# A change to a kernel

A Trainium2 kernel in Tile. Each change is traced through the code before it is run; then its result is given, and at the end why.

## The inputs

From the reference program:

~~~python
D_MODEL = 1024
BATCH = 1
SEQ = 512
DEPTH = 2
GRID_W = 64
D_MIX = D_MODEL
ATTN_WIDTH = D_MIX // 2
SSD_WIDTH = D_MIX - ATTN_WIDTH
HEAD_DIM = 64
N_Q_HEADS = ATTN_WIDTH // HEAD_DIM
N_KV_HEADS = 2
KV_WIDTH = N_KV_HEADS * HEAD_DIM
Q_BLOCK = 128
ROPE_THETA = 10000.0
ROPE_AXIS_DIM = HEAD_DIM // 2
SSD_HEAD_DIM = 64
SSD_HEADS = SSD_WIDTH // SSD_HEAD_DIM
SSD_GROUPS = 2
D_STATE = 128
D_CONV = 5
CONV_PAD = D_CONV // 2
CHUNK = 128
CONV_CH = SSD_WIDTH + 2 * SSD_GROUPS * D_STATE
DT_MIN = 0.001
DT_MAX = 0.1
D_IN_PROJ = ATTN_WIDTH + 2 * KV_WIDTH + SSD_WIDTH + CONV_CH + 2 * SSD_HEADS
D_FF = -(-8 * D_MODEL // (3 * 256)) * 256
EPS = 1e-6
DEPTH_2 = 1
HG_HEADS = 8
HG_HEAD_DIM = 128
HG_WIDTH = HG_HEADS * HG_HEAD_DIM
HG_CHUNK = 64
LRU_WIDTH = D_MODEL
LRU_HEADS = 8
LRU_HEAD_DIM = LRU_WIDTH // LRU_HEADS
LRU_CONV = 4
LRU_C = 8.0
CONV_WIDTH = D_MODEL
CONV_KERNEL = 31
N_BRANCH = 3
D_FF_2 = 2816
_first_inputs = second_inputs
_narrow_inputs = second_inputs
def setup_inputs(seed=0):
    out = dict(first_inputs(seed))
    for name, value in second_inputs(seed + 1).items():
        if name != "x":
            out[name + "_2"] = value
    return out
def setup_inputs(seed=0):
    import zlib
    import numpy as np
    out = dict(_drawn_inputs(seed))
    spreads = {}
    factors = {'q_norm_w': 8.0,
     'k_norm_w': 8.0,
     'cv_dw_b_2': 3.15,
     'cv_ln_g_2': 5.155,
     'cv_ln_b_2': 5.108}
    for name, (base, spread) in spreads.items():
        noise = np.random.default_rng([zlib.crc32(name.encode()), seed]).standard_normal(out[name].shape)
        drawn = base * np.exp(spread * noise) if base else spread * noise
        out[name] = __import__('jax').numpy.asarray(drawn.astype(out[name].dtype))
    for name, factor in factors.items():
        out[name] = (out[name] * factor).astype(out[name].dtype)
    return out
~~~

## The kernel

This version passes the check below. Parts that the changes do not touch are left out, as marked.

~~~python
import math
from contextlib import ExitStack
import numpy as np
import concourse.bass as bass
import concourse.tile as tile
from concourse import mybir
from concourse._compat import with_exitstack
F32 = mybir.dt.float32
F32R = mybir.dt.float32r
U8 = mybir.dt.uint8
AF = mybir.ActivationFunctionType
ALU = mybir.AluOpType
AX = mybir.AxisListType
PSUM = bass.MemoryType.PSUM
P = 128
T = 512
D = 1024
KD = D // P
NCH = T // P
FF = 2816
NF = FF // P
DEPTH = 2
LEVELS = (16, 8, 4, 2, 1)
class VecLayout:
    def __init__(self):
        self.at = {}
        self.n = 0
    def add(self, name, cols):
        assert name not in self.at
        self.at[name] = self.n
        self.n += cols
def vec_layout():
    v = VecLayout()
    for i in range(DEPTH):
        v.add(f"nm{i}", 8)
        v.add(f"nf{i}", 8)
        v.add(f"cw{i}", 40)
        v.add(f"cb{i}", 8)
        v.add(f"sn{i}", 4)
        v.add(f"ds{i}", 4)
        v.add(f"qn{i}", 1)
        v.add(f"kn{i}", 1)
    v.add("fn", 8)
    v.add("ng1", 8)
    v.add("nm", 8)
    v.add("ng2", 8)
    v.add("nl", 8)
    v.add("bin", 88)
    v.add("hgn", 1)
    v.add("lcw", 32)
    v.add("lcb", 8)
    v.add("lgb", 16)
    v.add("lam", 8)
    v.add("dww", 31 * 8)
    v.add("dwb", 8)
    v.add("lng", 8)
    v.add("lnb", 8)
    return v
VL = vec_layout()
W1 = ((10, 80), (9, 140), (0, 121), (83, 100), (115, 178), (141, 201), (0, 13))
W2 = ((0, 20), (15, 363), (0, 300), (150, 190), (363, 450), (450, 632), (50, 300), (300, 580),
      (580, 610), (560, 640), (640, 680))
def weave(*streams):
    ev = []
    for n, (_, steps, b, e) in enumerate(streams):
        ev += [(b + (e - b) * (k + 0.5) / steps, n) for k in range(steps)]
    for _, n in sorted(ev):
        next(streams[n][0], None)
    for g, *_ in streams:
        for _ in g:
            pass
@with_exitstack
def emit(ctx, tc, a, stages=None):
    nc = tc.nc
    V, S, G, PE = nc.vector, nc.scalar, nc.gpsimd, nc.tensor
    cp = ctx.enter_context(tc.tile_pool(name="const", bufs=1))
    xp = ctx.enter_context(tc.tile_pool(name="xres", bufs=8))
    wp = ctx.enter_context(tc.tile_pool(name="w", bufs=3))
    tp = ctx.enter_context(tc.tile_pool(name="t", bufs=70))
    pp = ctx.enter_context(tc.tile_pool(name="pad", bufs=3))
    sp = ctx.enter_context(tc.tile_pool(name="small", bufs=2))
    pm = ctx.enter_context(tc.tile_pool(name="pm", bufs=4, space=PSUM))
    pa = ctx.enter_context(tc.tile_pool(name="pa", bufs=4, space=PSUM))
    def tt(name="t"):
        return tp.tile([P, T], F32, tag="t", name=name)
    def tr(name="tr"):
        return tp.tile([P, T], F32R, tag="t", name=name)
    def small(n, name, bufs=1):
        return sp.tile([P, n], F32, tag=name, name=name, bufs=bufs)
    def mmps(name="mm"):
        return pm.tile([P, T], F32, tag="mm", name=name)
    def axps(name="ax"):
        return pa.tile([P, T], F32, tag="ax", name=name)
    def f(t):
        return t.bitcast(F32)
    vec = cp.tile([P, VL.n], F32, name="vec")
    cst = cp.tile([P, 7 * P], F32, name="cst")
    ones = cp.tile([P, P], F32, name="ones")
    eps6 = cp.tile([P, 1], F32, name="eps6")
    eps5 = cp.tile([P, 1], F32, name="eps5")
    row1 = cp.tile([P, DEPTH * 32], F32, name="row1")
    def col(name, j=0):
        c = VL.at[name] + j
        return vec[:, c:c + 1]
    IDENT, BD, LE, GE, GT, LT = (cst[:, j * P:(j + 1) * P] for j in range(6))
    ahead = [1]
    def soon(n):
        return tc.high_priority(offset=n)
    def wload(ap, n):
        r = wp.tile([P, 1024], F32, tag="wr", name="wr", bufs=2)
# ... lines 111 to 116 left out
        h = wp.tile([P, 1024], F32R, tag="wh", name="wh")
        l = wp.tile([P, 1024], F32R, tag="wl", name="wl")
        with soon(ahead[0]):
            S.copy(h[:, :n], rv)
            V.tensor_sub(l[:, :n], rv, f(h[:, :n]))
        return h, l
    def mm3(ps, L, R, first, last):
        (lh, ll), (rh, rl) = L, R
        PE.matmul(ps, lhsT=lh, rhs=rh, start=first, stop=False)
        PE.matmul(ps, lhsT=lh, rhs=rl, start=False, stop=False)
        PE.matmul(ps, lhsT=ll, rhs=rh, start=False, stop=last)
    def blk(w, j):
        return tuple(t[:, j * P:(j + 1) * P] for t in w)
    def gemm(wap, xs, name="mm"):
        n = len(xs)
        ps = mmps(name)
        for k0 in range(0, n, 8):
            m = min(8, n - k0)
            w = wap if isinstance(wap, tuple) else wload(wap[:, k0:k0 + m], m * P)
            for j in range(m):
                mm3(ps, blk(w, j), xs[k0 + j], k0 + j == 0, k0 + j == n - 1)
        return ps
    def split_to(h, l, src, scale=None):
        if scale is None:
            S.copy(h, src)
            V.tensor_sub(l, src, f(h))
        else:
            S.activation(h, src, AF.Copy, scale=scale)
            V.scalar_tensor_tensor(l, src, scale, f(h), ALU.mult, ALU.subtract)
    def xsplit(src, scale=None):
        h, l = tr("xh"), tr("xl")
        split_to(h, l, src, scale)
        return h, l
    def rsqrt_of(dst, src, scale, eps, fine=False):
        ln = S.activation(dst, src, AF.Ln, scale=scale, bias=eps)
        if fine:
            fine_ln.append(ln)
        S.activation(dst, dst, AF.Exp, scale=-0.5)
    def ones_sum(tiles, lhsT=None):
        acc = tiles[0]
        if len(tiles) > 1:
            acc = tt("acc")
            V.tensor_add(acc, tiles[0], tiles[1])
            for s in tiles[2:]:
                V.tensor_add(acc, acc, s)
        ps = axps("sum")
        PE.matmul(ps, lhsT=ones if lhsT is None else lhsT, rhs=acc, start=True, stop=True)
        return ps, acc
    def sumsq(X):
        acc = tt("ssq")
        S.activation(acc, X[0], AF.Square)
        for x in X[1:]:
            s = tt("sq")
            S.activation(s, x, AF.Square)
            V.tensor_add(acc, acc, s)
        return acc
    def norm_stat(X):
        acc = sumsq(X)
        ps, _ = ones_sum([acc])
        rstd = tt("rstd")
        rsqrt_of(rstd, ps, 1.0 / D, eps6, True)
        return rstd, acc
    def token_stat(acc):
        rn = small(4, "rn")
        ps = axps("rn")
        for c in range(NCH):
            PE.matmul(ps[:, c:c + 1], lhsT=acc[:, c * P:(c + 1) * P], rhs=ones[:, 0:1],
                      start=True, stop=True)
        rsqrt_of(rn, ps[:, 0:4], 1.0 / D, eps6, True)
        return rn
    fine_ln = []
    nc.sync.dma_start(vec, a["vec"])
    first = wload(a["win0"][4], KD * P)
    X = []
    for k in range(KD):
        t = xp.tile([P, T], F32, tag="x", name="x")
        nc.sync.dma_start(t, a["xT"][k])
        X.append(t)
    nc.sync.dma_start(cst, a["cst"])
    nc.sync.dma_start(row1, a["row1"])
    V.memset(ones, 1.0)
    V.memset(eps6, 1e-6)
    V.memset(eps5, 1e-5)
    def add_x(d, ps):
        V.tensor_add(X[d], X[d], ps)
    def ffn(nw, gate, up, down, half_scale, fold=False):
        XS = [xsplit(X[k], nw(k)) for k in range(KD)]
        rstd, _ = norm_stat(X)
        if fold:
            rstd = folded(rstd)
        if half_scale:
            rs2 = tt("rs2")
            V.tensor_scalar_mul(rs2, rstd, 0.5)
        else:
            rs2 = rstd
        NH = NF // 2
        for hf in range(2):
            H = []
            for j in range(hf * NH, hf * NH + NH):
                pg = gemm(gate(j), XS)
                pu = gemm(up(j), XS)
                g = tt("g")
                V.tensor_mul(g, pg, rstd)
                S.activation(g, g, AF.Silu)
                V.tensor_mul(g, g, pu)
                h, l = tr("h"), tr("l")
                split_to(h, l, g)
                H.append((h, l))
            for d in range(KD):
                pd = gemm(down(d)[:, hf * NH:hf * NH + NH], H)
                t = tt("dn")
                V.tensor_mul(t, pd, rs2)
                V.tensor_add(X[d], X[d], t)
    def conv_taps(dst, pad, wname, bname, ntap, j, base=0):
        S.activation(dst, pad[:, base:base + T], AF.Identity,
                     scale=col(wname, j * ntap), bias=col(bname, j))
        for i in range(1, ntap):
            V.scalar_tensor_tensor(dst, pad[:, base + i:base + i + T], col(wname, j * ntap + i),
                                   dst, ALU.mult, ALU.add)
    SWAP = [(j + 16) % 32 for j in range(32)]
    def headnorm_rope(raw, w, cos, sin):
        s = tt("hsq")
        S.activation(s, raw, AF.Square)
        ps = axps("hss")
        PE.matmul(ps, lhsT=BD, rhs=s, start=True, stop=True)
        rsqrt_of(s, ps, 1.0 / 64, eps6)
        V.scalar_tensor_tensor(raw, raw, w, s, ALU.mult, ALU.mult)
        sh = tt("sh")
        V.stream_shuffle(sh, raw, SWAP)
        V.tensor_mul(raw, raw, cos)
        V.tensor_mul(sh, sh, sin)
        V.tensor_add(raw, raw, sh)
        return raw
    def layer1(i):
        XS = [xsplit(X[k], col(f"nm{i}", k)) for k in range(KD)]
        rstd, acc = norm_stat(X)
        rn = token_stat(acc)
        win = a[f"win{i}"]
        cos, sin = tt("cos"), tt("sin")
        nc.sync.dma_start(cos, a["cos"])
        nc.sync.dma_start(sin, a["sin"])
        KH = [tr("KH") for _ in range(2)]
        KL = [tr("KL") for _ in range(2)]
        QA = []
        wq8 = small(1, "wq8")
        V.tensor_scalar_mul(wq8, col(f"qn{i}"), 0.125)
        def keys():
            kr = tt("k")
            V.tensor_mul(kr, gemm(first if i == 0 else win[4], XS), rstd)
            yield
            kr = headnorm_rope(kr, col(f"kn{i}"), cos, sin)
            for g in range(2):
                own, oth = slice(64 * g, 64 * g + 64), slice(64 - 64 * g, 128 - 64 * g)
                for dst in (own, oth):
                    S.copy(KH[g][dst], kr[own])
                for dst in (own, oth):
                    V.tensor_sub(KL[g][dst], kr[own], f(KH[g][own]))
            yield
        def queries(j):
            qr = tt("q")
            V.tensor_mul(qr, gemm(win[j], XS), rstd)
            yield
            qr = headnorm_rope(qr, wq8, cos, sin)
            for hh in range(2):
                own, oth = slice(64 * hh, 64 * hh + 64), slice(64 - 64 * hh, 128 - 64 * hh)
                A = tr("QA")
                S.copy(A[own], qr[own])
                V.tensor_sub(A[oth], qr[own], f(A[own]))
                QA.append(A)
            yield
        vall = tt("VV")
        VV = [vall[:, c * P:(c + 1) * P] for c in range(NCH)]
        u = small(64, "u")
        uv = u.rearrange("p (d c h) -> p d c h", d=2, c=NCH)
        wv = []
        def values(c):
            if not wv:
                wv.extend(wload(a[f"wvdt{i}"][q], 4 * 144) for q in range(2))
            ps = axps("vdt")
            for k in range(KD):
                w = tuple(t[:, (k % 4) * 144:(k % 4) * 144 + 144] for t in wv[k // 4])
                xk = tuple(t[:, c * P:(c + 1) * P] for t in XS[k])
                mm3(ps[:, :144], xk, w, k == 0, k == KD - 1)
            r = rn[:, c:c + 1]
            S.activation(VV[c], ps[:, :P], AF.Copy, scale=r)
            V.scalar_tensor_tensor(uv[:, :, c, :], ps[:, P:144].rearrange("p (d h) -> p d h", d=2),
                                   r, row1[:, i * 32:i * 32 + 16].rearrange("p (d h) -> p d h", d=2),
                                   ALU.mult, ALU.add)
        MA = [tt("m") for _ in range(4)]
        def score(hd, c, Pn, sm):
            A, g = QA[hd], hd // 4
            ps = axps("s")
            sl = slice(c * P, (c + 1) * P)
            PE.matmul(ps, lhsT=A[:, sl], rhs=KH[g], start=True, stop=False)
            PE.matmul(ps, lhsT=A[:, sl], rhs=KL[g], start=False, stop=True)
            nm = small(1, "nm", 8)
            V.reduce_max(nm, ps, axis=AX.X, negate=True)
            p = tt("p")
            S.activation(p, ps, AF.Exp, bias=nm, accum_out=sm[:, c:c + 1])
            Pn.append(p)
        def turn(kt, Pn):
            ps = axps("pt")
            for c in range(NCH):
                PE.transpose(ps[:, c * P:(c + 1) * P], Pn[c][:, kt * P:(kt + 1) * P], IDENT)
            p = tt("pT")
            S.copy(p, ps)
            return p
        def weigh(j, kt, PT, sm, pav):
            v0 = 64 * (j // 2)
            for hh in range(2):
                PE.matmul(pav[64 * hh:64 * hh + 64], lhsT=VV[kt][:, v0:v0 + 64], rhs=PT[hh],
                          start=kt == 0, stop=kt == 3)
            if kt == 3:
                ps = axps("rs")
                for c in range(NCH):
                    for hh in range(2):
                        PE.matmul(ps[64 * hh:64 * hh + 64, c * P:(c + 1) * P],
                                  lhsT=sm[hh][:, c:c + 1].to_broadcast([P, 64]), rhs=IDENT,
                                  start=True, stop=True)
                S.copy(MA[j], ps)
                V.tensor_mul(MA[j], MA[j], pav)
        def attention():
            prev = wait = pav = None
            for j in range(5):
                Pn, sm = ([], []), [small(4, "sm", 4) for _ in range(2)]
                for c in range(NCH):
                    PT = []
                    for hh in range(2):
                        if prev is not None:
                            PT.append(turn(c, prev[0][hh]))
                        if j < 4:
                            score(2 * j + hh, c, Pn[hh], sm[hh])
                            if c == 3:
                                V.reciprocal(sm[hh], sm[hh])
                        if wait is not None and hh == 0:
                            if wait[1] == 0:
                                pav = axps("av")
                            weigh(*wait, pav)
                            wait = None
                        yield
                    if prev is not None:
                        wait = (j - 1, c, PT, prev[1])
                prev = (Pn, sm)
            weigh(*wait, pav)
            yield
        XBC, Z = [], []
        def convs():
            for j0 in range(0, 8, 2):
                js, pads, ts = (j0, j0 + 1), [], []
                for j in js:
                    ps = gemm(win[9 + j], XS)
                    pad = pp.tile([P, 544], F32, tag="pad", name="pad")
                    G.memset(pad[:, 0:2], 0.0)
                    G.memset(pad[:, 2 + T:4 + T], 0.0)
                    V.tensor_mul(pad[:, 2:2 + T], ps, rstd)
                    pads.append(pad)
                    if j == j0:
                        yield
                for j, pad in zip(js, pads):
                    t = tt("xbc")
                    S.activation(t, pad[:, 0:T], AF.Identity, scale=col(f"cw{i}", j * 5), bias=col(f"cb{i}", j))
                    ts.append(t)
                for n in range(1, 5):
                    for j, pad, t in zip(js, pads, ts):
                        V.scalar_tensor_tensor(t, pad[:, n:n + T], col(f"cw{i}", j * 5 + n), t,
                                               ALU.mult, ALU.add)
                for t in ts:
                    S.activation(t, t, AF.Silu)
                XBC.extend(ts)
                yield
        def zs():
            for j0 in (0, 2):
                for j in (j0, j0 + 1):
                    z = tt("z")
                    V.tensor_mul(z, gemm(win[5 + j], XS), rstd)
                    Z.append(z)
                    if j == j0:
                        yield
                for j in (j0, j0 + 1):
                    S.activation(Z[j], Z[j], AF.Silu)
                yield
        dt, ac, ex, coef = small(64, "dt"), small(64, "ac"), small(128, "ex"), small(64, "coef")
        def hcol(t, dr, c, h0, n):
            o = dr * 32 + c * 8 + h0
            return t[:, o:o + n]
        def steps_dt():
            e, d, q = small(64, "e"), small(64, "d"), small(64, "q")
            S.activation(e, u, AF.Abs)
            S.activation(e, e, AF.Exp, scale=-1.0)
            V.tensor_scalar_add(d, e, 2.0)
            V.reciprocal(d, d)
            V.tensor_mul(e, e, d)
            V.tensor_mul(d, e, e)
            V.tensor_scalar_mul(q, d, 1.0 / 17)
            for n in (15, 13, 11, 9, 7, 5, 3):
                V.scalar_tensor_tensor(q, q, 1.0 / n, d, ALU.add, ALU.mult)
            V.scalar_tensor_tensor(q, q, 1.0, e, ALU.add, ALU.mult)
            V.tensor_scalar(u, u, 0.0, 0.5, ALU.max, ALU.mult)
            V.tensor_add(u, u, q)
            V.tensor_scalar_mul(dt, u, 2.0)
            ea = small(16, "ea")
            S.activation(ea, row1[:, i * 32 + 16:i * 32 + 32], AF.Exp)
            V.tensor_scalar_mul(ea, ea, -1.0)
            for dr in range(2):
                V.tensor_mul(ac[:, dr * 32:dr * 32 + 32].rearrange("p (c h) -> p c h", c=NCH),
                             dt[:, dr * 32:dr * 32 + 32].rearrange("p (c h) -> p c h", c=NCH),
                             ea[:, dr * 8:dr * 8 + 8].unsqueeze(1).to_broadcast([P, NCH, 8]))
            ps = axps("pe")
            PE.matmul(ps[:, 0:32], lhsT=GT, rhs=ac[:, 0:32], start=True, stop=True)
            PE.matmul(ps[:, 32:64], lhsT=LT, rhs=ac[:, 32:64], start=True, stop=True)
            PE.matmul(ps[:, 64:128], lhsT=ones, rhs=ac, start=True, stop=True)
            S.activation(ex, ps[:, :128], AF.Exp)
            V.tensor_mul(coef, ex[:, :64], dt)
        XN, BN, HS, Y, mixed = [], [], {}, {}, [None] * 4
        def by_head(t):
            return t.rearrange("p (h e) -> p h e", h=4)
        def state(g, dr, c, prev):
            xw = tt("xw")
            V.tensor_mul(by_head(xw[:, :256]), by_head(XN[c][:, g * 256:g * 256 + 256]),
                         hcol(coef, dr, c, 4 * g, 4).unsqueeze(2).to_broadcast([P, 4, 64]))
            ps = axps("st")
            PE.matmul(ps[:, :256], lhsT=BN[g][:, c * P:(c + 1) * P], rhs=xw[:, :256],
                      start=True, stop=True)
            hs = xw[:, 256:512]
            if prev is None:
                S.copy(hs, ps[:, :256])
            else:
                V.tensor_mul(by_head(hs), by_head(prev),
                             hcol(ex, 2 + dr, c, 4 * g, 4).unsqueeze(2).to_broadcast([P, 4, 64]))
                V.tensor_add(hs, hs, ps[:, :256])
            HS[g, dr, c + 1 if dr == 0 else c - 1] = hs
            return hs
        def masked(src, keep_le, strict, name):
            t = tt(name)
            sg = 1 if keep_le else -1
            G.affine_select(out=by_head(t), in_=src.unsqueeze(2).to_broadcast([P, 4, P]),
                            pattern=[[0, 4], [-sg, P]], compare_op=ALU.is_gt if strict else ALU.is_ge,
                            fill=0.0, base=0, channel_multiplier=sg)
            return t
        def decay(g, c):
            Lf = masked(hcol(ac, 0, c, 4 * g, 4), True, True, "L")
            Lb = masked(hcol(ac, 1, c, 4 * g, 4), False, True, "L")
            Df = masked(hcol(dt, 0, c, 4 * g, 4), False, False, "dsel")
            Db = masked(hcol(dt, 1, c, 4 * g, 4), True, False, "dsel")
            pe = axps("E")
            for h in range(4):
                o = pe[:, h * P:(h + 1) * P]
                PE.matmul(o, lhsT=Lf[:, h * P:(h + 1) * P], rhs=LE, start=True, stop=False)
                PE.matmul(o, lhsT=Lb[:, h * P:(h + 1) * P], rhs=GE, start=False, stop=True)
            psc = axps("sc")
            sl = slice(c * P, (c + 1) * P)
            PE.matmul(psc[:, :P], lhsT=XBC[4 + g][:, sl], rhs=XBC[6 + g][:, sl], start=True, stop=True)
            V.tensor_add(Df, Df, Db)
            V.tensor_mul(by_head(Df), by_head(Df), psc[:, :P].unsqueeze(1).to_broadcast([P, 4, P]))
            W = Db
            S.activation(W, pe, AF.Exp)
            V.tensor_mul(W, W, Df)
            return W
        def inside(g, c, W):
            ps = axps("yd")
            for h in range(4):
                hd = 4 * g + h
                PE.matmul(ps[64 * (h % 2):64 * (h % 2) + 64, (h // 2) * P:(h // 2) * P + P],
                          lhsT=XN[c][:, hd * 64:hd * 64 + 64], rhs=W[:, h * P:(h + 1) * P],
                          start=True, stop=True)
            sl = slice(c * P, (c + 1) * P)
            for jj in range(2):
                j = 2 * g + jj
                if c == 0:
                    Y[j] = tt("y")
                V.scalar_tensor_tensor(Y[j][:, sl], XBC[j][:, sl], col(f"ds{i}", j),
                                       ps[:, jj * P:(jj + 1) * P], ALU.mult, ALU.add)
        def between(j, dr):
            g, jj = j // 2, j % 2
            c0 = 1 if dr == 0 else 0
            po, pr = axps("yo"), axps("rep")
            for c in range(c0, c0 + 3):
                ar = small(P, "ar", 4)
                V.tensor_copy(ar.rearrange("p (h e) -> p h e", h=2),
                              hcol(ac, dr, c, 2 * j, 2).unsqueeze(2).to_broadcast([P, 2, 64]))
                sl = slice(c * P, (c + 1) * P)
                PE.matmul(pr[:, sl], lhsT=ar, rhs=LE if dr == 0 else GE, start=True, stop=True)
                PE.matmul(po[:, sl], lhsT=HS[g, dr, c][:, jj * P:(jj + 1) * P],
                          rhs=XBC[6 + g][:, sl], start=True, stop=True)
            sl = slice(c0 * P, (c0 + 3) * P)
            er = tt("er")
            S.activation(er[:, sl], pr[:, sl], AF.Exp)
            V.tensor_mul(er[:, sl], er[:, sl], po[:, sl])
            V.tensor_add(Y[j][:, sl], Y[j][:, sl], er[:, sl])
            if dr == 1:
                V.tensor_mul(Y[j], Y[j], Z[j])
        def gnorm(g):
            js = (2 * g, 2 * g + 1)
            sq = [tt("ysq") for _ in js]
            for s_, j in zip(sq, js):
                S.activation(s_, Y[j], AF.Square)
            ps, _ = ones_sum(sq)
            rg = sq[0]
            rsqrt_of(rg, ps, 1.0 / 256, eps6)
            for j in js:
                V.tensor_mul(Y[j], Y[j], rg)
                mixed[j] = xsplit(Y[j], col(f"sn{i}", j))
        def ssd():
            for c in range(NCH):
                ps = axps("xn")
                for j in range(4):
                    PE.transpose(ps[:, j * P:(j + 1) * P], XBC[j][:, c * P:(c + 1) * P], IDENT)
                XN.append(tt("xn"))
                S.copy(XN[c], ps)
                if c % 2:
                    yield
            for g in range(2):
                ps = axps("bn")
                for c in range(NCH):
                    PE.transpose(ps[:, c * P:(c + 1) * P], XBC[4 + g][:, c * P:(c + 1) * P], IDENT)
                BN.append(tt("bn"))
                S.copy(BN[g], ps)
                yield
            side = []
            for g in range(2):
                def states(g=g):
                    prev = {0: None, 1: None}
                    for n in range(3):
                        for dr in range(2):
                            prev[dr] = state(g, dr, n if dr == 0 else 3 - n, prev[dr])
                        yield
                def ends(g=g):
                    for jj in range(2):
                        for dr in range(2):
                            between(2 * g + jj, dr)
                            yield
                    gnorm(g)
                    yield
                side.append((states(), ends()))
            W = None
            for n in range(9):
                if n < 8:
                    Wn = decay(n // 4, n % 4)
                    yield
                if n > 0:
                    inside((n - 1) // 4, (n - 1) % 4, W)
                W = Wn
                if n < 4:
                    next(side[0][0], None)
                else:
                    next(side[0][1], None)
                    next(side[1][0], None)
                yield
            for _ in side[1][1]:
                yield
        def out_half(part):
            ms = [xsplit(m) for m in MA] if part == 0 else mixed
            for dd in range(KD):
                add_x(dd, gemm(a[f"wout{i}"][dd][:, part:part + 4], ms))
                yield
        def prep():
            k, q = keys(), queries(0)
            next(k)
            yield
            next(q)
            yield
            next(k)
            values(0)
            values(1)
            yield
            next(q)
            values(2)
            values(3)
            yield
            steps_dt()
            yield
        def more_queries():
            for j in range(1, 4):
                yield from queries(j)
        weave((prep(), 5, *W1[6]), (more_queries(), 6, *W1[0]), (attention(), 41, *W1[1]), (convs(), 8, *W1[2]),
              (zs(), 4, *W1[3]), (ssd(), 27, *W1[4]), (out_half(0), 8, *W1[5]))
        for _ in out_half(4):
            pass
    def folded(rstd):
        sq = [tt("sq") for _ in range(2)]
        for k in range(KD):
            s_ = sq[0] if k == 0 else tt("sq")
            S.activation(s_, X[k], AF.Square, scale=col("fn", k))
            if k:
                V.tensor_add(sq[0], sq[0], s_)
        ps, _ = ones_sum([sq[0]])
        r2, both = sq[1], sq[0]
        S.activation(r2, rstd, AF.Square)
        V.tensor_mul(r2, r2, ps)
        rsqrt_of(r2, r2, 1.0 / D, eps6, True)
        V.tensor_mul(both, r2, rstd)
        for k in range(KD):
            V.scalar_tensor_tensor(X[k], X[k], col("fn", k), rstd, ALU.mult, ALU.mult)
        return both
    def mixer2():
        XR = [xsplit(X[k], col("nm", k)) for k in range(KD)]
        rstd, acc = norm_stat(X)
        rn = token_stat(acc)
        XS = []
        for k in range(KD):
            t = tt("xn")
            V.tensor_mul(t, X[k], rstd)
            XS.append(xsplit(t, col("nm", k)))
        win = a["wmix"]
        lam = vec[:, VL.at["lam"]:VL.at["lam"] + 8]
        e, d, q, n8, p8 = (small(8, f"sp{j}") for j in range(5))
        S.activation(e, lam, AF.Abs)
        S.activation(e, e, AF.Exp, scale=-1.0)
        V.tensor_scalar_add(d, e, 2.0)
        V.reciprocal(d, d)
# ... lines 627 to 629 left out
        for n in (15, 13, 11, 9, 7, 5, 3):
            V.scalar_tensor_tensor(q, q, 1.0 / n, d, ALU.add, ALU.mult)
        V.scalar_tensor_tensor(q, q, 1.0, e, ALU.add, ALU.mult)
        V.tensor_scalar(e, lam, 0.0, 0.5, ALU.min, ALU.mult)
        V.tensor_sub(q, q, e)
        V.tensor_scalar_mul(p8, q, 16.0)
        V.tensor_scalar_mul(n8, q, -16.0)
        def proj(j):
            return gemm(win[j], XS)
        CU, YC = [], []
        csum = []
        def conv31(c):
            pads, ts = [], []
            for j in (c, c + 1):
                pc, pb = proj(40 + j), proj(48 + j)
                s_ = tt("sg")
                S.activation(s_, pb, AF.Sigmoid, bias=col("bin", 56 + j))
                pad = pp.tile([P, 544], F32, tag="pad", name="pad")
                G.memset(pad[:, 0:30], 0.0)
                V.scalar_tensor_tensor(pad[:, 30:30 + T], pc, col("bin", 48 + j), s_,
                                       ALU.add, ALU.mult)
                pads.append(pad)
                yield
            for j, pad in zip((c, c + 1), pads):
                t = tt("cu")
                S.activation(t, pad[:, 0:T], AF.Identity, scale=col("dww", j * 31), bias=col("dwb", j))
                ts.append(t)
            for n in range(1, 31):
                for j, pad, t in zip((c, c + 1), pads, ts):
                    V.scalar_tensor_tensor(t, pad[:, n:n + T], col("dww", j * 31 + n), t,
                                           ALU.mult, ALU.add)
                if n < 30 and n % 3 == 0:
                    yield
            for t in ts:
                if not csum:
                    csum.append(tt("mu"))
                    V.tensor_copy(csum[0], t)
                else:
                    V.tensor_add(csum[0], csum[0], t)
            CU.extend(ts)
            yield
        def convs(c0, c1):
            for c in range(c0, c1, 2):
                yield from conv31(c)
        def cnorm():
            mu = csum[0]
            ps, _ = ones_sum([mu])
            S.mul(mu, ps, 1.0 / D)
            acc = tt("ssq")
            for n, t in enumerate(CU):
                V.tensor_sub(t, t, mu)
                if n == 0:
                    S.activation(acc, t, AF.Square)
                else:
                    s_ = tt("sq")
                    S.activation(s_, t, AF.Square)
                    V.tensor_add(acc, acc, s_)
                yield
            ps, _ = ones_sum([acc])
            rsqrt_of(acc, ps, 1.0 / D, eps5, True)
            yield
            for c in range(8):
                V.tensor_mul(CU[c], CU[c], acc)
                S.activation(CU[c], CU[c], AF.Silu, scale=col("lng", c), bias=col("lnb", c))
                YC.append(xsplit(CU[c]))
                yield
        YL = []
        def lru(c):
            px = proj(24 + c)
            pad = pp.tile([P, 544], F32, tag="pad", name="pad")
# ... lines 700 to 732 left out
        def lrus():
            for c in range(0, 8, 2):
                for _ in zip(lru(c), lru(c + 1)):
                    yield
        hg = {}
        def hgrn_consts():
            mf = tt("mf")
            nc.sync.dma_start(mf[:, :6 * 64], a["masks"])
            masks = tp.tile([P, 6, 256], U8, tag="t", name="masks")
# ... lines 742 to 748 left out
            SC = [tt("SC") for _ in range(2)]
            both = tt("SD")
            SD = [both[:, j * 256:(j + 1) * 256] for j in range(2)]
# ... lines 752 to 754 left out
        VN = []
# ... lines 756 to 777 left out
        YH = {}
        def halves(t, m):
            v = t.rearrange("p (b m) -> p b m", m=2 * m)
            return v[:, :, 0:m], v[:, :, m:2 * m]
        def pairs(lhs, rhs):
            ps = axps("lv")
            for c in range(NCH):
                for b in range(2):
                    sl = slice(c * P + 64 * b, c * P + 64 * b + 64)
                    PE.matmul(ps[64 * b:64 * b + 64, c * 64:c * 64 + 64], lhsT=lhs[:, sl], rhs=rhs[:, sl],
                              start=True, stop=True)
            return ps[:, :256]
        def cross(d):
            ps = axps("lv")
            for c in range(NCH):
                r = 64 * (c % 2)
                PE.matmul(ps[r:r + 64, (c // 2) * 64:(c // 2) * 64 + 64], lhsT=d[:, c * P:c * P + 64],
                          rhs=d[:, c * P + 64:c * P + P], start=True, stop=True)
            return ps[:, :128]
        def by_half(t):
            return t.rearrange("p (c t) -> p c t", t=64)
        def by_chunk(t):
            return t.rearrange("p (c t) -> p c t", t=P)
        pre = {}
        def head_in(h):
# ... lines 803 to 805 left out
            L = tt("L")
# ... lines 807 to 824 left out
        def head(h):
# ... lines 826 to 874 left out
            for c in range(3):
                PE.transpose(ps[:, c * P:(c + 1) * P], kt[:, c * P:(c + 1) * P], IDENT)
            S.copy(kt[:, :3 * P], ps[:, :3 * P])
            qt = tt("qt")
            S.activation(qt[:, P:], b128[:, P:], AF.Exp)
# ... lines 880 to 884 left out
            for c in range(3):
                PE.matmul(pst[:, c * P:(c + 1) * P], lhsT=kt[:, c * P:(c + 1) * P], rhs=vn[c][:, vs],
                          start=True, stop=True)
            st = tt("st")
            S.copy(st[:, 0:P], pst[:, 0:P])
            for c in range(1, 3):
                V.scalar_tensor_tensor(st[:, c * P:(c + 1) * P], st[:, (c - 1) * P:c * P],
                                       dec[:, c:c + 1], pst[:, c * P:(c + 1) * P], ALU.mult, ALU.add)
            yield
            po = axps("o")
            for c in range(NCH):
                sl = slice(c * P, (c + 1) * P)
                PE.matmul(po[:, sl], lhsT=vn[c][:, vs], rhs=sc[:, sl], start=True, stop=c == 0)
                if c:
                    PE.matmul(po[:, sl], lhsT=st[:, (c - 1) * P:c * P], rhs=qt[:, sl],
                              start=False, stop=True)
            o = tt("o")
            S.activation(o, po, AF.Square)
            yield
            ps, _ = ones_sum([o])
            rsqrt_of(o, ps, 1.0 / P, eps6)
            V.scalar_tensor_tensor(o, po, col("hgn"), o, ALU.mult, ALU.mult)
            V.tensor_mul(o, o, gt)
            YH[h] = o
            yield
        def heads():
            for _ in zip(head_in(0), head_in(1)):
                yield
            for h in range(0, 8, 2):
                nxt = zip(head_in(h + 2), head_in(h + 3)) if h < 6 else iter(())
                g0, g1 = head(h), head(h + 1)
                for n in range(12):
                    next(g0)
                    next(g1)
                    if n >= 6 and n % 2 == 0:
                        next(nxt, None)
                    yield
        def vals(hv):
            if hv == 0:
                hgrn_consts()
            yield from values(hv)
        M, GA = [], []
        def gate(b, e_):
            s_ = tt("sb")
            S.activation(s_, proj(56 + 8 * b + e_), AF.Sigmoid, bias=col("bin", 64 + 8 * b + e_))
            return s_
        def branch(b, ys):
            ys = ys()
            for e_ in range(8):
                s_ = GA[e_] if b == 2 else gate(b, e_)
                ps = gemm(a["wbr"][b][e_], ys)
                with soon(1):
                    V.tensor_mul(s_, s_, ps)
                    if len(M) < 8:
                        M.append(s_)
                    else:
                        V.tensor_add(M[e_], M[e_], s_)
                yield
        def gates():
            for e_ in range(8):
                GA.append(gate(2, e_))
                yield
        weave((vals(0), 2, *W2[0]), (heads(), 51, *W2[1]), (lrus(), 20, *W2[2]), (vals(1), 2, *W2[3]),
              (branch(1, lambda: [xsplit(y) for y in YL]), 8, *W2[4]),
              (branch(0, lambda: [xsplit(YH[h]) for h in range(8)]), 8, *W2[5]),
              (convs(0, 2), 12, *W2[6]), (convs(2, 8), 36, *W2[7]), (cnorm(), 17, *W2[8]), (gates(), 8, *W2[9]),
              (branch(2, lambda: YC), 8, *W2[10]))
        MS = [xsplit(M[e_]) for e_ in range(8)]
        for d_ in range(KD):
            add_x(d_, gemm(a["wom"][d_], MS))
    def final2():
        rstd, _ = norm_stat(X)
        for k in range(KD):
            t = tt("out")
            V.scalar_tensor_tensor(t, X[k], col("nl", k), rstd, ALU.mult, ALU.mult)
            nc.sync.dma_start(a["outT"][k], t)
    run = stages if stages is not None else ("l0", "f0", "l1", "f1", "a", "m", "b", "n2")
    for st in run:
        ahead[0] = 200 if st == "m" else 10
        if st in ("l0", "l1"):
            layer1(int(st[1]))
        elif st in ("f0", "f1"):
            i = int(st[1])
            ffn(lambda k: col(f"nf{i}", k), lambda j: a[f"wg{i}"][j], lambda j: a[f"wu{i}"][j],
                lambda d: a[f"wd{i}"][d], False)
        elif st in ("a", "b"):
            n = "1" if st == "a" else "2"
            if st == "a":
                fng = small(8, "fng")
                V.tensor_mul(fng, vec[:, VL.at["fn"]:VL.at["fn"] + 8], vec[:, VL.at["ng1"]:VL.at["ng1"] + 8])
                nw = lambda k: fng[:, k:k + 1]
# ... lines 976 to 987 left out
ACT_SETS = {
# ... lines 989 to 993 left out
    11: (AF.Gelu_apprx_tanh, AF.Tanh),
    18: (AF.Silu, AF.Tanh),
}
def place_act_loads(nc, fine_ln=()):
    fine_ln = set(fine_ln)
    def serves(s, x):
        return x.func in ACT_SETS[s] and not (s == 6 and x.name in fine_ln)
    special = {fn for fns in ACT_SETS.values() for fn in fns}
    for bb in nc.cur_f.blocks:
        ins = list(bb.instructions)
        acts = [i for i, x in enumerate(ins)
                if x.opcode == "Activation" and x.func in special]
        loads, cur = {}, None
        for n, i in enumerate(acts):
            if cur is not None and serves(cur, ins[i]):
                continue
            def run(s):
                k = n
                while k < len(acts) and serves(s, ins[acts[k]]):
                    k += 1
                return k
            cur = max((s for s in ACT_SETS if serves(s, ins[i])), key=run)
            loads[i] = cur
        if loads:
            out = []
            for i, x in enumerate(ins):
                if i in loads:
                    out.append(mybir.InstLoadActFuncSet(
                        name=nc.get_next_instruction_name(), act_func_set_id=loads[i],
                        engine=mybir.EngineType.Activation))
                out.append(x)
            bb.instructions[:] = out
def pack(w):
    k, e = w.shape
    return np.ascontiguousarray(w.reshape(k // P, P, e // P, P).transpose(2, 1, 0, 3))
def cols(v):
    return np.asarray(v).reshape(-1, P).T
def taps(w):
    k, c = w.shape
    return w.reshape(k, c // P, P).transpose(2, 1, 0).reshape(P, -1)
def constants():
    cst = np.zeros((P, 7 * P), np.float32)
    p = np.arange(P)[:, None]
    c = np.arange(P)[None, :]
    for j, m in enumerate((p == c, p // 64 == c // 64, p <= c, p >= c, p > c, p < c)):
        cst[:, j * P:(j + 1) * P] = m
    t = np.arange(T)
# ... lines 1041 to 1056 left out
def layout(inp):
# ... lines 1058 to 1061 left out
    def put(name, m):
        vec[:, VL.at[name]:VL.at[name] + m.shape[1]] = m
    row1 = np.zeros((P, DEPTH * 32), np.float32)
    for i in range(DEPTH):
# ... lines 1066 to 1071 left out
        put(f"qn{i}", np.tile(g["q_norm_w"][i], 2)[:, None])
        put(f"kn{i}", np.tile(g["k_norm_w"][i], 2)[:, None])
# ... lines 1074 to 1113 left out
def kernel(**inputs):
# ... lines 1115 to 1119 left out
    for name, v in arrays.items():
        a[name] = nc.dram_tensor(name, v.shape, mybir.dt.from_np(v.dtype), kind="ExternalInput").ap()
    a["outT"] = nc.dram_tensor("outT", (KD, P, T), F32, kind="ExternalOutput").ap()
# ... lines 1123 to 1128 left out
~~~

## The check

Each version is built for the chip and then run in the instruction-level simulator with its race detector on. The run must end, and the outputs must be finite and agree with the reference within bounds. A version can fail by a data race, a semaphore race, a deadlock, NaN or inf, wrong values, a read of memory that it has not written, or a refusal by the build. The simulator fills memory that was never written with NaN and refuses most reads of bytes that still belong to an earlier tile. Tile gives a tile its slot at its first write; tiles of one tag take their slots in the order in which the code first writes them, while other ready work may be reordered; a deadlock over slots is found when the kernel is built. The race detector takes semaphore waits and drains, with what follows from them, as order. Queue order serves between TensorE's matmuls and transposes, except in the row-tile case below; on another engine it does not order a compute instruction's write after an earlier compute instruction's read, whatever the distance. It also counts as data races, when nothing orders them, two engines on one PSUM bank and 32-partition quadrant, reads included; two matmuls from different row tiles of one tiling mode into one bank and quadrant; and two Pool instructions in which different Q7 cores both read or both write the same 16 partitions, the cores being counted from each operand's start partition. A wait on an engine's compute instruction covers its earlier compute instructions. Most reads of SBUF or PSUM bytes last written under another tensor's name are refused, padding included.

## Change 1, to the kernel above

~~~diff
--- before.py
+++ after.py
@@ -57,7 +57,7 @@
     v.add("lnb", 8)
     return v
 VL = vec_layout()
-W1 = ((10, 80), (9, 140), (0, 121), (83, 100), (115, 178), (141, 201), (0, 13))
+W1 = ((6, 80), (25, 132), (0, 121), (61, 186), (115, 178), (141, 209), (0, 13))
 W2 = ((0, 20), (15, 363), (0, 300), (150, 190), (363, 450), (450, 632), (50, 300), (300, 580),
       (580, 610), (560, 640), (640, 680))
 def weave(*streams):
@@ -175,14 +175,13 @@
         ps, _ = ones_sum([acc])
         rstd = tt("rstd")
         rsqrt_of(rstd, ps, 1.0 / D, eps6, True)
-        return rstd, acc
-    def token_stat(acc):
+        return rstd
+    def by_token(rstd):
         rn = small(4, "rn")
         ps = axps("rn")
         for c in range(NCH):
-            PE.matmul(ps[:, c:c + 1], lhsT=acc[:, c * P:(c + 1) * P], rhs=ones[:, 0:1],
-                      start=True, stop=True)
-        rsqrt_of(rn, ps[:, 0:4], 1.0 / D, eps6, True)
+            PE.transpose(ps[:, c * P:(c + 1) * P], rstd[:, c * P:(c + 1) * P], IDENT)
+        S.copy(rn.unsqueeze(2), ps.rearrange("p (c t) -> p c t", t=P)[:, :, 0:1])
         return rn
     fine_ln = []
     nc.sync.dma_start(vec, a["vec"])
@@ -201,7 +200,7 @@
         V.tensor_add(X[d], X[d], ps)
     def ffn(nw, gate, up, down, half_scale, fold=False):
         XS = [xsplit(X[k], nw(k)) for k in range(KD)]
-        rstd, _ = norm_stat(X)
+        rstd = norm_stat(X)
         if fold:
             rstd = folded(rstd)
         if half_scale:
@@ -249,8 +248,8 @@
         return raw
     def layer1(i):
         XS = [xsplit(X[k], col(f"nm{i}", k)) for k in range(KD)]
-        rstd, acc = norm_stat(X)
-        rn = token_stat(acc)
+        rstd = norm_stat(X)
+        rn = by_token(rstd)
         win = a[f"win{i}"]
         cos, sin = tt("cos"), tt("sin")
         nc.sync.dma_start(cos, a["cos"])
@@ -405,15 +404,15 @@
             S.activation(e, e, AF.Exp, scale=-1.0)
             V.tensor_scalar_add(d, e, 2.0)
             V.reciprocal(d, d)
-            V.tensor_mul(e, e, d)
-            V.tensor_mul(d, e, e)
-            V.tensor_scalar_mul(q, d, 1.0 / 17)
+            G.tensor_mul(e, e, d)
+            G.tensor_mul(d, e, e)
+            G.tensor_scalar_mul(q, d, 1.0 / 17)
             for n in (15, 13, 11, 9, 7, 5, 3):
-                V.scalar_tensor_tensor(q, q, 1.0 / n, d, ALU.add, ALU.mult)
-            V.scalar_tensor_tensor(q, q, 1.0, e, ALU.add, ALU.mult)
-            V.tensor_scalar(u, u, 0.0, 0.5, ALU.max, ALU.mult)
-            V.tensor_add(u, u, q)
-            V.tensor_scalar_mul(dt, u, 2.0)
+                G.scalar_tensor_tensor(q, q, 1.0 / n, d, ALU.add, ALU.mult)
+            G.scalar_tensor_tensor(q, q, 1.0, e, ALU.add, ALU.mult)
+            G.tensor_scalar(u, u, 0.0, 0.5, ALU.max, ALU.mult)
+            G.tensor_add(u, u, q)
+            G.tensor_scalar_mul(dt, u, 2.0)
             ea = small(16, "ea")
             S.activation(ea, row1[:, i * 32 + 16:i * 32 + 32], AF.Exp)
             V.tensor_scalar_mul(ea, ea, -1.0)
@@ -610,8 +609,8 @@
         return both
     def mixer2():
         XR = [xsplit(X[k], col("nm", k)) for k in range(KD)]
-        rstd, acc = norm_stat(X)
-        rn = token_stat(acc)
+        rstd = norm_stat(X)
+        rn = by_token(rstd)
         XS = []
         for k in range(KD):
             t = tt("xn")
@@ -953,7 +952,7 @@
         for d_ in range(KD):
             add_x(d_, gemm(a["wom"][d_], MS))
     def final2():
-        rstd, _ = norm_stat(X)
+        rstd = norm_stat(X)
         for k in range(KD):
             t = tt("out")
             V.scalar_tensor_tensor(t, X[k], col("nl", k), rstd, ALU.mult, ALU.mult)
~~~

### Trace

**Step 1. The diff, hunk by hunk.**
- `W1`: new step counts and spans for the seven streams of layer 1. It changes the order in which the code emits them.
- `norm_stat` returns only `rstd`. `token_stat` becomes `by_token`: four transposes into one `ax` bank, then one ScalarE copy into `rn` [128,4].
- `ffn`, `layer1`, `mixer2`, `final2`: callers adapted to the single result.
- `steps_dt`: a run of [128,64] operations on `e, d, q, u, dt` moves from `V` to `G`.

**Step 2. Does `by_token` give rstd per token?**
`ones_sum` multiplies by an all-ones `lhsT`, so all 128 rows of `rstd` hold the same value per token. Transposing block c puts token c*128+t on partition t in every column. `ps.rearrange("p (c t) -> p c t", t=P)[:, :, 0:1]` takes columns 0, 128, 256, 384 as [128,4,1], which matches `rn.unsqueeze(2)`. The 512 fp32 columns fill exactly one bank, and all are written before the read. The Trainium skill's PSUM page says a transpose of 1- or 2-byte elements writes in pairs; these are fp32, so that warning does not apply. The operands start at partition 0.

**Step 3. Is `IDENT` written before that use, and are the callers whole?**
`nc.sync.dma_start(cst, a["cst"])` is emitted before any stage, and Tile orders the read after it. No remaining printed line uses `acc` from `norm_stat` or calls `token_stat`. `fine_ln` keeps the `rstd` logarithm. This closes.

**Step 4. Are the GpSimd operands legal?**
`e, d, q, u, dt` all come from `small(64, ...)`, so they are SBUF; no PSUM operand reaches `G`. Every operand starts at partition 0, so core k handles partitions 16k to 16k+15 in each instruction, reading only what the same core wrote. The cross-engine edges (`V.reciprocal(d, d)` before, `V.tensor_mul(ac...)` after) are Tile dependencies. The Trainium skill does not say whether the three-operand form `scalar_tensor_tensor` exists on GpSimd; this stays a small residual risk of refusal.

**Step 5. Event times of the new weave.**
`weave` places step k at b+(e-b)(k+0.5)/steps.
- prep, 5 over (0,13): 1.3, 3.9, 6.5, 9.1, 11.7.
- queries, 6 over (6,80): 12.2, 24.5, 36.8, 49.2, 61.5, 73.8.
- attention, 41 over (25,132): step s at 25+2.61(s+0.5).
- convs, 8 over (0,121): 7.6 up to 113.4.
- zs, 4 over (61,186): 76.6, 107.9, 139.1, 170.4.
- ssd, 27 over (115,178): step s at 115+2.333(s+0.5).
- out_half(0), 8 over (141,209): first at 145.25.

**Step 6. Does attention find its queries?**
Each `queries(j)` appends to `QA` on its second step. `QA[0:2]` come at 9.1, then pairs at 24.5, 49.2 and 73.8. Attention's j=0 starts at 26.3, j=1 (step 8) at 47.2, j=2 (step 16) at 68.1, j=3 (step 24) at 88.9. Each pair is there first. `KH` and `KL` are emitted at 6.5, and `VV` is complete at 9.1. This closes.

**Step 7. Are `MA` and `XBC` complete when used?**
The last `weigh` is attention step 40 at 130.7, which finishes `MA[3]`. `xsplit(m) for m in MA` runs at 145.25. `XBC.extend(ts)` completes at 113.4; the first ssd step is at 116.2. Both close.

**Step 8. Is `Z` ready when ssd gates with it?**
The zs steps, by hand: step 0 (76.6) appends `Z[0]`. Step 1 (107.9) appends `Z[1]` and runs `S.activation(Z[j], Z[j], AF.Silu)` on both. Step 2 (139.1) appends raw `Z[2]` and yields at `if j == j0: yield`. Step 3 (170.4) appends `Z[3]` and only then applies Silu to `Z[2]` and `Z[3]`.

The ssd steps: 0 and 1 are the `xn` transposes, 2 and 3 the `bn` ones. In the loop `for n in range(9)`, n=0..7 take two steps each, 4 to 19, and n=8 takes step 20. `side[0][1]` advances at n=4..8: `between(0,0)`, `between(0,1)` (step 15, 151.2), `between(1,0)`, `between(1,1)` (step 19), `gnorm(0)`. These use `Z[0]` and `Z[1]`, finished at 107.9.

Then `for _ in side[1][1]: yield` gives step 21 (165.2) `between(2,0)`, step 22 `between(2,1)`, step 23 `between(3,0)`, step 24 `between(3,1)`, step 25 `gnorm(1)`.

Step 22 falls at 115+63*22.5/27 = 167.5, before 170.4. There `if dr == 1: V.tensor_mul(Y[j], Y[j], Z[j])` runs for j=2 with `Z[2]` as the raw projection. The list entry exists, so no Python error arises. Tile follows the emitted order: the multiply reads raw `Z[2]`, and the later Silu becomes an ordered write after that read. No race and no unwritten read result.

Step 24 is at 172.2, after 170.4, so `Z[3]` is correct. Only j=2 is gated by z in place of silu(z).

**Step 9. Does the earlier schedule confirm the count?**
With (83,100), zs finished at 97.9, long before ssd's 115, so the passing order gave activated values. The fault belongs to the new span.

**Step 10. How large is the error?**
Channels 256 to 383 of `Y` in both layers are multiplied by z rather than z·sigmoid(z). For z near ±1 the factor is off by 1.4 to 3.7 times. `gnorm(1)` then normalises across j=2 and j=3 together, so the second tile's scale is wrong too. This enters the residual through `out_half(4)`. Nothing here divides by zero or overflows: `rsqrt_of` takes a sum of squares plus eps.

**Step 11. Slots of tag `t`.**
`XS` now lives until the last zs gemm at 170.4. Near 145: XS 16, rstd 1, XBC 8, Z 3, XN 4, BN 2, states 6, Y 2, split `MA` 8, `MA` 4, decay 4, about 58 of 70. Later, `XN`, `BN` and most of `XBC` are released by the end of step 20. No slot cycle appears. Around the `wv` pair (6.5 to 9.1) only the convs gemm at 7.6 intervenes, so three `wh` slots suffice.

**Step 12. Weighing.**
The certain fault is `between(2,1)` at 167.5 reading `Z[2]` before its Silu at 170.4. It is fixed in emission order and hence holds on every schedule. Refusal of a GpSimd instruction would come earlier but nothing printed supports it. The forecast is finite outputs that differ from the reference beyond the bounds.

Verdict before the run: it gives wrong values (chance of passing: 4 in 100).

### Result

The version was refused by the build.

~~~text
ValueError: I-463: Engine Pool is invalid for TensorScalarPtr instruction. Must be DVE. A scalar_tensor_tensor runs only on the Vector engine (DVE), and the compiler refuses the program. Use nc.vector.scalar_tensor_tensor
  line 590, in layer1: weave((prep(), 5, *W1[6]), (more_queries(), 6, *W1[0]), (attention(), 41, *W1[1]), (convs(), 8, *W1[2]),
  line 68, in weave: next(streams[n][0], None)
  line 585, in prep: steps_dt()
  line 411, in steps_dt: G.scalar_tensor_tensor(q, q, 1.0 / n, d, ALU.add, ALU.mult)
~~~

## Trying a fix

The build names line 411 in `steps_dt`, `G.scalar_tensor_tensor(q, q, 1.0 / n, d, ALU.add, ALU.mult)`, and says that this form runs only on the Vector engine. The change set it off by turning `V` into `G`. The call with `1.0` and `e`, after the loop, has the same fault. The refusal falls in `prep`, while the instructions are still being emitted, so it hides a second fault, that of step 8: `between(2,1)` at 167.5 multiplies by `Z[2]`, whose Silu comes at 170.4. A repair that keeps the chain on GpSimd must supply the add and the multiply in forms that GpSimd takes, and end the Silu work first. An add followed by a multiply keeps the chain on GpSimd, where a return to `V` would undo the move. Ending the zs span at 180 leaves ssd where it stood.

~~~diff
--- before.py
+++ after.py
@@ -58,5 +58,5 @@
     return v
 VL = vec_layout()
-W1 = ((6, 80), (25, 132), (0, 121), (61, 186), (115, 178), (141, 209), (0, 13))
+W1 = ((6, 80), (25, 132), (0, 121), (61, 180), (115, 178), (141, 209), (0, 13))
 W2 = ((0, 20), (15, 363), (0, 300), (150, 190), (363, 450), (450, 632), (50, 300), (300, 580),
       (580, 610), (560, 640), (640, 680))
@@ -409,6 +409,8 @@
             G.tensor_scalar_mul(q, d, 1.0 / 17)
             for n in (15, 13, 11, 9, 7, 5, 3):
-                G.scalar_tensor_tensor(q, q, 1.0 / n, d, ALU.add, ALU.mult)
-            G.scalar_tensor_tensor(q, q, 1.0, e, ALU.add, ALU.mult)
+                G.tensor_scalar_add(q, q, 1.0 / n)
+                G.tensor_mul(q, q, d)
+            G.tensor_scalar_add(q, q, 1.0)
+            G.tensor_mul(q, q, e)
             G.tensor_scalar(u, u, 0.0, 0.5, ALU.max, ALU.mult)
             G.tensor_add(u, u, q)
~~~

Each fused call becomes two GpSimd calls with the same arithmetic, all starting at partition 0. The last zs step moves to 61+119*3.5/4 = 165.1, before `between(2,1)` at 167.5, so both gates of group 1 read activated values. `Z[3]` takes its slot a little earlier, when the first group's states are already free; the peak of tag `t` stays near 64 of 70. The remaining risk is a refusal of another GpSimd form, such as the max-and-multiply `tensor_scalar`. Chance of passing: 85 in 100.

The patched version passed the check.

The run confirms that the patched version builds and passes; it was not run on a chip. The add and multiply pairs cure the fault for the check and keep the chain on GpSimd, at the price of eight more Pool instructions per layer. The zs span gives up its end at 186 for 180; no run tested that edit alone. `Z.append(z)` still publishes tiles before their Silu, so appending them afterwards would guard later spans.

## Why change 1 failed

The rule that decides the case is the message's: the fused three-operand form exists for the Vector engine only. Shape and memory play no part, since `q`, `d` and `e` are [128, 64] SBUF tiles. Before the change the same expressions stood on `V`, which protected them. The other moved operations, such as `G.tensor_scalar` with its max and multiply, stay on `G` in the patched version and build there.

On a chip. The build refuses this version, so no program exists and nothing reaches a chip.

The trace in hindsight. Step 4 had the instruction in hand. It checked memory and start partitions, then left whether `scalar_tensor_tensor` exists on GpSimd as "a small residual risk of refusal". Step 12 set it aside because "nothing printed supports it", although a refusal precedes any wrong value. In the printed code before the change every `scalar_tensor_tensor` stands on `V`, while `G` issues only `memset` and `affine_select`. That was no proof, but reason to rank the move first.

Step 8's second fault recounts correctly, but no run showed it: the build stopped earlier, and the patched version puts the last zs step at 165.1, before `between(2,1)` at 167.5. Wrong values remain the likely outcome of the span (61, 186) alone. Step 12's "certain" fault therefore stands only behind the refusal. Step 1 misdescribes `W1`: its pairs are spans only, four of the seven change, and the step counts stand unchanged in the `weave` call, as step 5 then uses them.

To carry over. When a change moves Vector instructions to GpSimd, check each instruction kind separately for that engine: `scalar_tensor_tensor` is refused on Pool, while `tensor_mul` and `tensor_scalar_add` build there. Rank an open engine-legality question ahead of a value fault, since the build meets it first.
